# Two decoder layers with gated FFNs, sparse attention, convolution and pooling

A Trainium2 kernel in raw Bass, and a series of changes to it. Each change is traced through the code, then its result is given.

Each of the `DEPTH` passes runs a gated FFN, a mixer (rotary and paged attention, an index branch, a causal convolution and a windowed pool) and a second FFN over `NT` = 264 columns. Weights stream as 156 units a pass through `RAW` = 6 raw slots; the scalar engine writes the rounded part into `w_hi`, the vector engine the remainder into `w_lo`, in `SPLIT` = 3 slots, and the tensor engine multiplies with `three` matmuls per block. Pool forms the FFN products and pool sums and issues the cache loads into `KV` = 4 slots. Order between engines comes from counting semaphores that are never reset, and so does most order between dependent instructions of one engine. `wait` turns a count within a pass into a threshold: `L * SIGNALS[name]`, plus the count, plus the start-up count in `FIRST`.

## The inputs

The reference program's inputs, by name, type and shape:

~~~text
x_prompt: float32 [1, 256, 1024]
x_sample: float32 [8, 1, 1024]
cache_k: float32 [2, 80, 128, 2, 64]
cache_v: float32 [2, 80, 128, 2, 64]
cache_kidx: float32 [2, 80, 128, 64]
state_conv: float32 [2, 8, 30, 256]
state_pool: float32 [2, 8, 15, 256]
page_table: int32 [8, 8]
ffn1_norm_pre: float32 [2, 1024]
ffn1_w_gate: float32 [2, 1024, 2816]
ffn1_w_up: float32 [2, 1024, 2816]
ffn1_w_down: float32 [2, 2816, 1024]
ffn1_norm_post: float32 [2, 1024]
mix_norm_pre: float32 [2, 1024]
w_in: float32 [2, 1024, 1860]
conv_dw: float32 [2, 31, 256]
conv_dw_bias: float32 [2, 256]
conv_ln_gain: float32 [2, 256]
conv_ln_bias: float32 [2, 256]
conv_pw: float32 [2, 256, 256]
pool_w: float32 [2, 4, 64, 64]
pool_scale: float32 [2, 256]
w_out: float32 [2, 1024, 1024]
mix_norm_post: float32 [2, 1024]
ffn2_norm_pre: float32 [2, 1024]
ffn2_w_gate: float32 [2, 1024, 2816]
ffn2_w_up: float32 [2, 1024, 2816]
ffn2_w_down: float32 [2, 2816, 1024]
ffn2_norm_post: float32 [2, 1024]
~~~

## The kernel

This version passes the check below. Parts that the changes do not touch are left out, as marked.

~~~python
from contextlib import ExitStack
import numpy as np
import concourse.bass as bass
from concourse import mybir
F32, F32R, I32 = mybir.dt.float32, mybir.dt.float32r, mybir.dt.int32
AL = mybir.AluOpType
ACT = mybir.ActivationFunctionType
AX = mybir.AxisListType
D, DFF, DEPTH = 1024, 2816, 2
NP, NB = 256, 8
NT = NP + NB
KD, KF = D // 128, DFF // 128
HD, NH, IH = 64, 8, 4
PAGE, NPG = 128, 8
PAST = PAGE * NPG
TOPK_P, TOPK_S = 64, 256
CK, PB = 31, 15
EPS = 1e-6
SCALE = HD ** -0.5
U_FFN = 3 * KF
N_IN, N_OUT = 16, 8
U_MIX = U_FFN
U_FFN2 = U_MIX + N_IN + N_OUT
UNITS = U_FFN2 + U_FFN
RAW, SPLIT, KV = 6, 3, 4
TAIL = 2
PRE1, POST1, PREM, POSTM, PRE2, POST2, PRE1N = (8 * i for i in range(7))
DW = 56
DWB, LNG, LNB, PSC = DW + 2 * CK, DW + 2 * CK + 2, DW + 2 * CK + 4, DW + 2 * CK + 6
NPAR = PSC + 2
C_ID, C_PERM, C_DUP, C_DUPP, C_SWAP, C_ONE = (128 * i for i in range(6))
C_COS = 768
C_SIN = C_COS + NT
C_CNT = C_SIN + NT
C_CA0 = C_CNT + 2 * NT
C_CA1 = C_CA0 + 128
C_WIM = C_CA1 + 256
C_WXM = C_WIM + 32
NCONST = C_WXM + 64
BIG = 1e30
TAKEN = -2e38
SIGNALS = dict(
    w_hi=UNITS, w_lo=UNITS, unit_done=UNITS,
    gs=2 * KF, silu=2 * KF, us=2 * KF, mid=2 * KF, h_hi=2 * KF, h_lo=2 * KF,
    y_done=14, y_out=24, sq_post=24, mm_post=24, rms_post=3, h_new=24,
    x_hi=24, x_lo=24, sq_pre=24, mm_pre=24, rms_pre=3, rstd=3,
    chunk=15, perm=8, rope=8, wi_t=1, wi_mask=1, wi_x=1, wi_w=1, swap=1, lq=1,
    idx_p=4, idx_relu=4, v_t=1, v_nat=1, idx_d=1, idx_dr=1, idx_s=1, idx_x=1,
# ... lines 49 to 51 left out
    o_shi=1, o_slo=1, dg=1,
    tanh=2, glu=2, conv=1, c_sum=1, c_cent=1, c_sq=1, c_var=1, c_rms=1, c_norm=1, c_silu=1,
    c_hi=1, c_lo=1, c_out=1, c_ohi=1, c_olo=1,
    pool_x=1, pool_y=1, pl_hi=1, pl_lo=1, pl_ohi=1, pl_olo=1,
    step=400, pstep=60, astep=40,
)
FIRST = dict(w_hi=2, w_lo=2, x_hi=8, x_lo=8, sq_pre=8, mm_pre=8, rms_pre=1, rstd=1)
def build(nc, xT, wts, par, cst, ptab, kT, vC, kxT, scT, spT,
          yT, okT, ovT, okiT, ocP, ocS, opP, opS):
    ctx = ExitStack()
    with ctx:
        at = [nc.sbuf_base + 64 - nc.sbuf_base % 64]
        def place(name, shape, dt, where=at):
            n = 4 * int(np.prod(shape[1:]))
            t = nc.alloc_sbuf_tensor_at(name, shape, dt, offset=where[0])
            where[0] += -(-n // 64) * 64
            assert where[0] <= nc.sbuf_usable_end, (name, where[0])
            return t
# ... lines 70 to 100 left out
        LA = place("LA", [128, NB, 64], F32)
        LQ = place("LQ", [128, 4, 32], F32)
# ... lines 103 to 112 left out
        X = place("X", [64, PAST + 1], F32, s1)
# ... lines 114 to 117 left out
        wk0 = place("wk0", [128, 128], F32, s2)
        vn = place("vn", [128, 2, 128], F32, s2)
        kiw = place("kiw", [128, NT], F32, s2)
        rd = place("rd", [32, PAST + 1], F32, s2)
        assert s2[0] <= s2_end
        bias_s = place("bias_s", [64, PAST + 1], F32)
        rtmp = place("rtmp", [128, 2, NT], F32)
        wi = place("wi", [128, 2, IH], F32)
        w4 = place("w4", [128, 32], F32)
        wx = place("wx", [32, 64], F32)
        kn = place("kn", [128, 4], F32)
        best = place("best", [128, 8], F32)
        best0 = place("best0", [128, 8], F32)
# ... lines 131 to 151 left out
        xp = place("xp", [128, 2, NT], F32, s_sq)
        pw = place("pw", [128, 2, NT], F32, s_sq)
        pa = place("pa", [128, PB + NP], F32)
        pb = place("pb", [128, PB + NP], F32)
        pl_hi = place("pl_hi", [128, 2, NT], F32R, s_sq)
        pl_lo = place("pl_lo", [128, 2, NT], F32R)
        assert s_kx[0] <= kx_end and s_gs[0] <= gs_end and s_sq[0] <= s_gs0
        PS = ctx.enter_context(nc.psum_tensor("PS", [128, 8, 512], F32))
        sem = {n: ctx.enter_context(nc.semaphore(n)) for n in SIGNALS}
        raw_full = [ctx.enter_context(nc.semaphore(f"raw_full{i}")) for i in range(RAW)]
        kv_full = [ctx.enter_context(nc.semaphore(f"kv_full{i}")) for i in range(KV)]
        setup, inputs, pars_full, kx_full, state_full, stored = (
            ctx.enter_context(nc.semaphore(n))
# ... lines 165 to 169 left out
        def says(name, ins, turns=1):
            made[name] = made.get(name, 0) + turns
            return ins.then_inc(sem[name], 1)
        def counted():
            for name, n in made.items():
                assert SIGNALS[name] == n, (name, n)
            made.clear()
        def wait(e, L, name, k):
            e.wait_ge(sem[name], L * SIGNALS[name] + (k + FIRST.get(name, 0)))
        ffn_loop = (KF - 1) // 3
        @block.sync
        def _(sp):
            for n in range(RAW):
                sp.dma_start(raw[:, n, :], wts[n]).then_inc(raw_full[n], 16)
            total = DEPTH * UNITS + TAIL
            turns = (total - RAW) // RAW
            with sp.Fori(0, turns) as i:
                for j in range(RAW):
                    sp.wait_ge(sem["w_hi"], i * RAW + (j + 1))
                    sp.wait_ge(sem["w_lo"], i * RAW + (j + 1))
                    sp.dma_start(raw[:, j, :], wts[bass.ds(i * RAW + (RAW + j), 1)].rearrange(
                        "a p n -> p (a n)")).then_inc(raw_full[j], 16)
            for n in range(RAW + turns * RAW, total):
                sp.wait_ge(sem["w_hi"], n - RAW + 1)
                sp.wait_ge(sem["w_lo"], n - RAW + 1)
                sp.dma_start(raw[:, n % RAW, :], wts[n]).then_inc(raw_full[n % RAW], 16)
        def raw_ready(e, L, u, i=0):
            e.wait_ge(raw_full[u % RAW], L * (16 * UNITS // RAW) + i * 16 + 16 * (u // RAW + 1))
        def split_free(e, L, u, i=0):
            e.wait_ge(sem["unit_done"], L * UNITS + i * RAW + (u - SPLIT + 1))
        @block.scalar
        def _(act):
            def split(L, u, i=0, turns=1, first=False):
                raw_ready(act, L, u, i)
                if not first:
                    split_free(act, L, u, i)
                says("w_hi", act.activation(w_hi[:, u % SPLIT, :], raw[:, u % RAW, :], ACT.Copy), turns)
            def pre(L, k0, gain):
                for d in range(KD):
                    wait(act, L, "h_new", k0 + d + 1)
                    says("x_hi", act.activation(x_hi[:, d, :], h[:, d, :], ACT.Copy,
                                                scale=pars[:, gain + d:gain + d + 1]))
                    if d >= 4:
                        wait(act, L, "mm_pre", k0 + d - 3)
                    says("sq_pre", act.activation(sq_pre[:, d % 4, :], h[:, d, :], ACT.Square))
                wait(act, L, "mm_pre", k0 + KD)
                says("rms_pre", act.activation(rstd[:, :], PS[:, 7, 0:NT], ACT.Sqrt,
                                               scale=1.0 / D, bias=epsb[:, :]))
            def post(L, n, nxt):
                for d in range(KD):
                    if n == 1:
                        act.wait_ge(sem["unit_done"], L * UNITS + (U_MIX + N_IN + d + 1))
                    elif d < KD - 1:
                        wait(act, L, "y_done", 7 * (n // 2) + d + 1)
                    else:
                        act.wait_ge(sem["unit_done"], L * UNITS + (U_FFN if n == 0 else UNITS))
                    says("y_out", act.activation(y[:, d, :], PS[:, d, 0:NT], ACT.Copy))
                wait(act, L, "mm_post", 8 * n + 8)
                says("rms_post", act.activation(rstd_post[:, :], PS[:, 0, 0:NT], ACT.Sqrt,
                                                scale=1.0 / D, bias=epsb[:, :]))
                pre(L, 8 * n, nxt)
            def ffn(L, u0, f0):
                def silu(f, i=0, turns=1):
                    wait(act, L, "gs", i * 3 + (f0 + f + 1))
                    says("silu", act.activation(gs[:, f % 3, :], gs[:, f % 3, :], ACT.Silu), turns)
                def hi(f, k, i=0, turns=1):
                    wait(act, L, "mid", i * 3 + (f0 + f + 1))
                    out = h_hi[:, k, :] if isinstance(k, int) else h_hi[:, bass.ds(k, 1), :]
                    says("h_hi", act.activation(out, us[:, f % 3, :], ACT.Copy), turns)
                split(L, u0 + 2)
                silu(0)
                split(L, u0 + 3)
                with act.Fori(0, ffn_loop) as i:
                    for f in range(1, 4):
                        split(L, u0 + 2 * f + 2, i, ffn_loop)
                        silu(f, i, ffn_loop)
                        split(L, u0 + 2 * f + 3, i, ffn_loop)
                        hi(f - 1, i * 3 + (f - 1), i, ffn_loop)
                split(L, u0 + 46)
                hi(KF - 1, KF - 1)
                split(L, u0 + 47)
                with act.Fori(0, 3) as i:
                    for k in range(48, 54):
                        split(L, u0 + k, i, 3)
                split(L, u0 + 66)
                split(L, u0 + 67)
            def mixer(L):
                u0 = U_MIX
                def rope_ready():
                    pass
# ... lines 260 to 273 left out
                says("idx_dr", act.activation(rd[:, PAST:], PS[0:32, 6, 0:1], ACT.Relu, scale=SCALE))
                for m in range(9, 13):
                    split(L, u0 + m)
                for c in range(2):
                    wait(act, L, "chunk", 11 + 2 * c)
                    says("tanh", act.activation(cg[:, c, :], cg[:, c, :], ACT.Tanh, scale=0.5))
                    if c == 0:
                        split(L, u0 + 13)
                        split(L, u0 + 14)
                for m in range(15, 18):
                    split(L, u0 + m)
                def exps(j):
                    wait(act, L, "s_masked", j + 1)
                    for a in range(2):
                        for b, (lo, hi) in enumerate(((0, 256), (256, 384))):
                            t = sp_[:, j % 2, a, lo:hi]
                            ins = act.activation(t, t, ACT.Exp, scale=SCALE,
                                                 bias=spm[:, j % 2, 2 * a + b:2 * a + b + 1],
                                                 accum_out=sps[:, j % 2, 2 * a + b:2 * a + b + 1])
                    says("p_exp", ins)
# ... lines 294 to 306 left out
                says("p_sexp", act.activation(psm[:, :], psm[:, :], ACT.Exp, scale=SCALE,
                                              bias=smx[:, 1:2], accum_out=smx[:, 2:3]))
                wait(act, L, "p_st", 1)
                says("p_stc", act.activation(pTs[:, :, :], PS[:, 7, :].rearrange(
                    "p (a b) -> p a b", a=NPG), ACT.Copy))
                wait(act, L, "v_used", NB)
                for q in range(4):
                    ins = act.activation(osb[32 * q:32 * q + 8, :, :], PS[32 * q:32 * q + 8, 2:4, 0:128], ACT.Copy)
# ... lines 315 to 326 left out
                wait(act, L, "c_silu", 1)
                says("c_hi", act.activation(cp_hi[:, :, :], cacc[:, :, :], ACT.Copy))
                wait(act, L, "pool_y", 1)
                says("pl_hi", act.activation(pl_hi[:, :, :], pw[:, :, :], ACT.Copy))
                wait(act, L, "c_out", 1)
                says("c_ohi", act.activation(h_hi[:, 0:2, :], PS[:, 4:6, 0:NT], ACT.Copy))
                act.wait_ge(sem["unit_done"], L * UNITS + (u0 + N_IN))
                for c in range(2):
                    ins = act.activation(h_hi[:, 2 + c, :], PS[:, 6 + c, 0:NT], ACT.Copy,
                                         scale=pars[:, PSC + c:PSC + c + 1])
                says("pl_ohi", ins)
                for m in range(18, 26):
                    split(L, u0 + m)
            act.wait_ge(inputs, 16 * 4)
            act.wait_ge(setup, 1)
            for u in range(2):
                act.wait_ge(raw_full[u], 16)
                act.activation(w_hi[:, u, :], raw[:, u, :], ACT.Copy).then_inc(sem["w_hi"], 1)
            for d in range(KD):
                act.activation(x_hi[:, d, :], h[:, d, :], ACT.Copy,
                               scale=pars[:, PRE1 + d:PRE1 + d + 1]).then_inc(sem["x_hi"], 1)
                if d >= 4:
                    act.wait_ge(sem["mm_pre"], d - 3)
                act.activation(sq_pre[:, d % 4, :], h[:, d, :], ACT.Square).then_inc(sem["sq_pre"], 1)
            act.wait_ge(sem["mm_pre"], KD)
            act.activation(rstd[:, :], PS[:, 7, 0:NT], ACT.Sqrt, scale=1.0 / D,
                           bias=epsb[:, :]).then_inc(sem["rms_pre"], 1)
            with act.Fori(0, DEPTH) as L:
                ffn(L, 0, 0)
# ... lines 356 to 362 left out
        def _(dve):
            tt, ts, stt = dve.tensor_tensor, dve.tensor_scalar, dve.scalar_tensor_tensor
            def split(L, u, i=0, turns=1):
                raw_ready(dve, L, u, i)
                split_free(dve, L, u, i)
                dve.wait_ge(sem["w_hi"], L * UNITS + i * RAW + (u + 1))
                says("w_lo", tt(w_lo[:, u % SPLIT, :], raw[:, u % RAW, :],
                                w_hi[:, u % SPLIT, :].bitcast(F32), AL.subtract), turns)
            def pre_lo(L, k, d, gain):
                wait(dve, L, "x_hi", k + d + 1)
                says("x_lo", stt(x_lo[:, d, :], h[:, d, :], pars[:, gain + d:gain + d + 1],
                                 x_hi[:, d, :].bitcast(F32), AL.mult, AL.subtract))
            def step(L, ins):
                says("step", ins)
                return made["step"]
            def after(L, k):
                wait(dve, L, "step", k)
            def post(L, n, gain, half, nxt):
                for d in range(KD):
                    wait(dve, L, "y_out", 8 * n + d + 1)
                    if d >= 4:
                        wait(dve, L, "mm_post", 8 * n + d - 3)
                    says("sq_post", tt(sq_post[:, d % 4, :], y[:, d, :], y[:, d, :], AL.mult))
                wait(dve, L, "rms_post", n + 1)
                after(L, step(L, dve.reciprocal(rstd_post[:, :], rstd_post[:, :])))
                scaled = []
                for d in range(KD + 2):
                    if d < KD:
                        scaled.append(step(L, stt(y[:, d, :], y[:, d, :], pars[:, gain + d:gain + d + 1],
                                                  rstd_post[:, :], AL.mult, AL.mult)))
                    if 0 < d <= KD:
                        after(L, scaled[d - 1])
                        says("h_new", stt(h[:, d - 1, :], y[:, d - 1, :], half, h[:, d - 1, :],
                                          AL.mult, AL.add))
                    if d > 1:
                        pre_lo(L, 8 * n, d - 2, nxt)
                wait(dve, L, "rms_pre", n + 1)
                says("rstd", dve.reciprocal(rstd[:, :], rstd[:, :]))
            def ffn(L, n, u0, f0):
                def gate(f, i=0, turns=1):
                    dve.wait_ge(sem["unit_done"], L * UNITS + i * RAW + (u0 + 2 * f + 1))
                    if not isinstance(i, int):
                        wait(dve, L, "mid", i * 3 + (f0 + f - 2)) if f0 + f - 2 >= 0 and f > 2 else \
                            wait(dve, L, "mid", i * 3 + (f0 + max(f - 2, 0)))
                    says("gs", tt(gs[:, f % 3, :], PS[:, 2 * (f % 3), 0:NT], rstd[:, :], AL.mult), turns)
                def up(f, i=0, turns=1):
                    dve.wait_ge(sem["unit_done"], L * UNITS + i * RAW + (u0 + 2 * f + 2))
                    wait(dve, L, "h_lo", i * 3 + (f0 + max(f - 2, 0)))
                    says("us", tt(us[:, f % 3, :], PS[:, 2 * (f % 3) + 1, 0:NT], rstd[:, :], AL.mult), turns)
                def lo(f, k, i=0, turns=1):
                    wait(dve, L, "h_hi", i * 3 + (f0 + f + 1))
                    if isinstance(k, int):
                        out, hi = h_lo[:, k, :], h_hi[:, k, :]
                    else:
                        out, hi = h_lo[:, bass.ds(k, 1), :], h_hi[:, bass.ds(k, 1), :]
                    says("h_lo", tt(out, us[:, f % 3, :], hi.bitcast(F32), AL.subtract), turns)
                split(L, u0 + 2)
                wait(dve, L, "rstd", n)
                gate(0)
                split(L, u0 + 3)
                up(0)
                with dve.Fori(0, ffn_loop) as i:
                    for f in range(1, 4):
                        split(L, u0 + 2 * f + 2, i, ffn_loop)
                        gate(f, i, ffn_loop)
                        split(L, u0 + 2 * f + 3, i, ffn_loop)
                        lo(f - 1, i * 3 + (f - 1), i, ffn_loop)
                        up(f, i, ffn_loop)
                split(L, u0 + 46)
                lo(KF - 1, KF - 1)
                split(L, u0 + 47)
                with dve.Fori(0, 3) as i:
                    for k in range(48, 54):
                        split(L, u0 + k, i, 3)
                split(L, u0 + 66)
                split(L, u0 + 67)
            def mixer(L):
                u0 = U_MIX
                perms, ropes = [0], [0]
                def chunk(m, *outs):
                    dve.wait_ge(sem["unit_done"], L * UNITS + (u0 + m + 1))
                    for n, (out, src, by) in enumerate(outs):
                        ins = stt(out, src, by[0], by[1], AL.mult, AL.mult)
                    says("chunk", ins)
                def plain(m, out):
                    chunk(m, (out, PS[:, m % 2, 0:NT], (1.0, rstd[:, :])))
                def rope(x, bank, own=None):
                    perms[0] += 1
                    wait(dve, L, "perm", perms[0])
                    tmp = rtmp[:, ropes[0] % 2, :]
                    if ropes[0] >= 2:
                        wait(dve, L, "rope", ropes[0] - 1)
                    tt(tmp, PS[:, bank, 0:NT], con[:, C_SIN:C_SIN + NT], AL.mult)
                    b = step(L, tt(x, x if own is None else own, con[:, C_COS:C_COS + NT], AL.mult))
                    after(L, b)
                    ropes[0] += 1
                    says("rope", tt(x, x, tmp, AL.add))
                split(L, u0 + 2)
                wait(dve, L, "rstd", 1)
                plain(0, qi[:, 0, :])
                split(L, u0 + 3)
                plain(1, qi[:, 1, :])
                split(L, u0 + 4)
# ... lines 466 to 515 left out
                rope(aq[:, 2, :], 2)
                split(L, u0 + 11)
                half_ = 0.5
                plain_cv = lambda m, c: chunk(m, (cv[:, c, :], PS[:, m % 2, 0:NT], (half_, rstd[:, :])))
                plain_cv(9, 0)
                rope(aq[:, 3, :], 3)
                wait(dve, L, "rope", 8)
                flat = LA[:, :, :].rearrange("p a b -> p (a b)")
                for j in range(4):
                    ins = dve.tensor_copy(flat[0:64, j * NB:j * NB + 456:65], aq[0:64, j, NP:])
                    ins = dve.tensor_copy(flat[64:128, (4 + j) * NB:(4 + j) * NB + 456:65], aq[64:128, j, NP:])
                says("la", ins)
                split(L, u0 + 12)
# ... lines 529 to 531 left out
                def glu(c):
                    wait(dve, L, "tanh", c + 1)
                    if c == 0:
                        dve.wait_ge(state_full, L * 32 + 32)
                    stt(gp[:, c, CK - 1:], cg[:, c, 0:NP], 1.0, cv[:, c, 0:NP], AL.add, AL.mult)
                    says("glu", stt(stc[:, c, :, CK - 1], cg[:, c, NP:], 1.0, cv[:, c, NP:], AL.add, AL.mult))
                glu(0)
                split(L, u0 + 14)
                plain(12, cg[:, 1, :])
                split(L, u0 + 15)
                glu(1)
                for c in range(2):
                    dve.wait_ge(sem["unit_done"], L * UNITS + (u0 + 13 + c + 1))
                    p = PS[:, (13 + c) % 2, 0:NT]
                    tt(pp[:, c, PB:], p[:, 0:NP], rstd[:, 0:NP], AL.mult)
                    tt(stp[:, c, :, PB], p[:, NP:], rstd[:, NP:], AL.mult)
                    says("chunk", tt(xp[:, c, :], p, rstd[:, :], AL.mult))
                    split(L, u0 + 16 + c)
                wait(dve, L, "chunk", 15)
# ... lines 551 to 583 left out
                def norm(j):
                    wait(dve, L, "p_exp", j + 1)
                    after(L, step(L, dve.reciprocal(sps[:, j % 2, :], sps[:, j % 2, :])))
                    for a in range(2):
                        for b, (lo, hi) in enumerate(((0, 256), (256, 384))):
                            t = sp_[:, j % 2, a, lo:hi]
                            ins = ts(t, t, sps[:, j % 2, 2 * a + b:2 * a + b + 1], None, AL.mult)
                    says("p_norm", ins)
# ... lines 592 to 613 left out
                says("p_snorm", ts(psm[:, :], psm[:, :], smx[:, 3:4], None, AL.mult))
                wait(dve, L, "p_snorm", 1)
                says("dg", ts(dg[:, :], con[0:64, C_ID:C_ID + 64], psm[:, PAST:], None, AL.mult))
                wait(dve, L, "o_st", 1)
# ... lines 618 to 664 left out
                for c in range(2):
                    ins = stt(h_lo[:, 2 + c, :], PS[:, 6 + c, 0:NT], pars[:, PSC + c:PSC + c + 1],
                              h_hi[:, 2 + c, :].bitcast(F32), AL.mult, AL.subtract)
                says("pl_olo", ins)
                for m in range(18, 26):
                    split(L, u0 + m)
            for t in (LA, LQ, gp, pp, osb):
                flat = t[:].rearrange("p a b -> p (a b)")
                dve.memset(flat, 0.0)
            dve.memset(epsb[:, :], EPS).then_inc(setup, 1)
            dve.wait_ge(inputs, 16 * 4)
            for u in range(2):
                dve.wait_ge(raw_full[u], 16)
                dve.wait_ge(sem["w_hi"], u + 1)
                tt(w_lo[:, u, :], raw[:, u, :], w_hi[:, u, :].bitcast(F32), AL.subtract).then_inc(sem["w_lo"], 1)
            for d in range(KD):
                dve.wait_ge(sem["x_hi"], d + 1)
                stt(x_lo[:, d, :], h[:, d, :], pars[:, PRE1 + d:PRE1 + d + 1],
                    x_hi[:, d, :].bitcast(F32), AL.mult, AL.subtract).then_inc(sem["x_lo"], 1)
            dve.wait_ge(sem["rms_pre"], 1)
            dve.reciprocal(rstd[:, :], rstd[:, :]).then_inc(sem["rstd"], 1)
            with dve.Fori(0, DEPTH) as L:
                ffn(L, 0, 0, 0)
# ... lines 688 to 697 left out
        def _(pe):
            def three(out, w, cols, hi, lo, start, stop):
                pe.matmul(out, w_hi[:, w, cols], hi, start=start, stop=False)
                pe.matmul(out, w_hi[:, w, cols], lo, start=False, stop=False)
                return pe.matmul(out, w_lo[:, w, cols], hi, start=False, stop=stop)
            def split_ready(L, u, i=0):
                pe.wait_ge(sem["w_lo"], L * UNITS + i * RAW + (u + 1))
            def col(k):
                return slice(128 * k, 128 * k + 128)
            def rows_by_k(out, u, xh, xl, each=None):
                for k in range(KD):
                    if each is not None:
                        each(k)
                    ins = three(out, u % SPLIT, col(k), xh[:, k, :], xl[:, k, :], k == 0, k == KD - 1)
                return ins
            def sums(L, n, sq, name, done, bank, each=None):
                for d in range(KD):
                    wait(pe, L, name, 8 * n + d + 1)
                    says(done, pe.matmul(PS[:, bank, 0:NT], ones, sq[:, d % 4, :],
                                         start=(d == 0), stop=(d == KD - 1)))
            def norms(L, n):
                sums(L, n, sq_post, "sq_post", "mm_post", 0)
                sums(L, n, sq_pre, "sq_pre", "mm_pre", 7)
            def ffn(L, n, u0, f0):
                def gate_up(f, i=0, turns=1, each=None):
                    for part in range(2):
                        u = u0 + 2 * f + part
                        split_ready(L, u, i)
                        if not isinstance(i, int):
                            wait(pe, L, ("gs", "us")[part], i * 3 + (f0 + max(f - 2, 0)))
                        ins = rows_by_k(PS[:, 2 * (f % 3) + part, 0:NT], u, x_hi, x_lo,
                                        each if part == 0 else None)
                        says("unit_done", ins, turns)
                def down(k, at_k, i=0, turns=1, order=range(KD), before={}, start=False, stop=False):
                    u = u0 + 2 * KF + k
                    split_ready(L, u, i)
                    wait(pe, L, "h_lo", i * 6 + (f0 + k + 1))
                    hi, lo = (t[:, at_k, :] if isinstance(at_k, int) else t[:, bass.ds(at_k, 1), :]
                              for t in (h_hi, h_lo))
                    for d in order:
                        if d in before:
                            wait(pe, L, "us", before[d])
                        ins = three(PS[:, d, 0:NT], u % SPLIT, col(d), hi, lo, start, stop)
                        if stop and d < KD - 1:
                            says("y_done", ins)
                    says("unit_done", ins, turns)
                gate_up(0, each=lambda k: wait(pe, L, "x_lo", 8 * (n - 1) + k + 1))
                with pe.Fori(0, ffn_loop) as i:
                    for f in range(1, 4):
                        gate_up(f, i, ffn_loop)
                down(0, 0, order=(6, 7, 2, 3, 4, 5, 0, 1), start=True,
                     before={2: f0 + 20, 4: f0 + 21, 0: f0 + 22})
                with pe.Fori(0, 3) as i:
                    for k in range(1, 7):
                        down(k, i * 6 + k, i, 3)
                for k in range(19, KF):
                    down(k, k, stop=(k == KF - 1))
            def mixer(L):
                u0 = U_MIX
                def unit(m, each=None):
                    split_ready(L, u0 + m)
                    if m >= 2:
                        wait(pe, L, "chunk", m - 1)
                    says("unit_done", rows_by_k(PS[:, m % 2, 0:NT], u0 + m, x_hi, x_lo, each))
                def perm(m, x, bank, which=C_PERM):
                    wait(pe, L, "chunk", m + 1)
                    return pe.matmul(PS[:, bank, 0:NT], con[:, which:which + 128], x, start=True, stop=True)
                unit(0, each=lambda k: wait(pe, L, "x_lo", k + 1))
                unit(1)
                unit(2)
# ... lines 768 to 776 left out
                says("perm", perm(3, ak[:, :], 7))
                wait(pe, L, "rope", 1)
                wait(pe, L, "wi_mask", 1)
                says("wi_x", pe.matmul(PS[0:32, 2, 0:64], w4[:, :], con[:, C_ONE:C_ONE + 64], start=True, stop=True))
                wait(pe, L, "rope", 2)
                for c in range(2):
                    ins = pe.matmul(PS[:, 3, NB * c:NB * c + NB], con[:, C_SWAP:C_SWAP + 128], qi[:, c, NP:],
                                    start=True, stop=True)
                says("swap", ins)
                unit(5)
                wait(pe, L, "rope", 3)
                wait(pe, L, "wi_w", 1)
                for hf in range(2):
# ... lines 790 to 793 left out
                    says("idx_p", ins)
                wait(pe, L, "rope", 4)
                for hf in range(2):
                    rows = slice(64 * hf, 64 * hf + 64)
# ... lines 798 to 806 left out
                says("perm", perm(5, aq[:, 0, :], 2))
                pe.wait_ge(kx_full, L * (16 * NB * NPG) + 16 * NB * NPG)
                for c in range(2):
                    wait(pe, L, "idx_relu", c + 1)
# ... lines 811 to 824 left out
                unit(8)
                wait(pe, L, "rope", 5)
                says("perm", perm(7, aq[:, 2, :], 2))
                unit(9)
# ... lines 829 to 832 left out
                def scores(j):
                    if j == 0:
                        wait(pe, L, "rope", 8)
                        wait(pe, L, "idx_x", 1)
                    if j >= 2:
# ... lines 838 to 872 left out
                for b in range(NB):
                    pe.wait_ge(kv_full[b % KV], L * 512 + 128 * (b // KV + 1))
                    for c in range(2):
                        ins = pe.matmul(PS[0:64, 4 + c, :], LA[:, b, :], kv[:, b % KV, 512 * c:512 * c + 512],
                                        start=(b == 0), stop=(b == NB - 1))
                    says("k_used", ins)
                for b in range(NB):
                    ins = pe.matmul(PS[0:64, 6, 0:1], LA[:, b, :], ak[:, NP + b:NP + b + 1],
                                    start=(b == 0), stop=(b == NB - 1))
                says("s_s", ins)
                wait(pe, L, "dg", 1)
                wait(pe, L, "o_lo", 3)
                pe.matmul(PS[:, 0, 0:64], ones[0:64, :], dg[:, :], start=True, stop=True)
                for c in range(NPG):
                    ins = pe.transpose(PS[:, 7, 64 * c:64 * c + 64], psm[:, 128 * c:128 * c + 128], ident[0:64, 0:64])
                says("p_st", ins)
                wait(pe, L, "p_stc", 1)
                for b in range(NB):
                    pe.wait_ge(kv_full[b % KV], L * 512 + 256 + 128 * (b // KV + 1))
                    q = 32 * (b % 4)
                    for c in range(NPG):
                        ins = pe.matmul(PS[q:q + 8, 2 + b // 4, 0:128], pTs[:, c, b::8],
                                        kv[:, b % KV, 128 * c:128 * c + 128], start=(c == 0), stop=(c == NPG - 1))
# ... lines 896 to 924 left out
                wait(pe, L, "c_olo", 1)
                wait(pe, L, "pl_olo", 1)
                for o in range(KD):
                    split_ready(L, u0 + N_IN + o)
# ... lines 929 to 931 left out
            for d in range(KD):
                pe.wait_ge(sem["sq_pre"], d + 1)
                pe.matmul(PS[:, 7, 0:NT], ones, sq_pre[:, d % 4, :], start=(d == 0),
                          stop=(d == KD - 1)).then_inc(sem["mm_pre"], 1)
            with pe.Fori(0, DEPTH) as L:
                ffn(L, 0, 0, 0)
# ... lines 938 to 944 left out
        def _(pool):
            def pstep(L, ins):
                says("pstep", ins)
                wait(pool, L, "pstep", made["pstep"])
            def ffn(L, f0):
                def mid(f, i=0, turns=1):
                    wait(pool, L, "silu", i * 3 + (f0 + f + 1))
                    wait(pool, L, "us", i * 3 + (f0 + f + 1))
                    says("mid", pool.tensor_tensor(us[:, f % 3, :], gs[:, f % 3, :], us[:, f % 3, :], AL.mult), turns)
                mid(0)
                with pool.Fori(0, ffn_loop) as i:
                    for f in range(1, 4):
                        mid(f, i, ffn_loop)
            def page(n):
                return pool.value_load(tab[0:1, bass.ds(n, 1)], min_val=0, max_val=kT.shape[1] - 1)
            def cache(L, b, src, free=None):
                with pool.Fori(0, NPG) as g:
                    if free is not None:
                        wait(pool, L, *free)
                    pg = page(g + b * NPG)
                    pool.dma_start(kv[:, b % KV, bass.ds(g * PAGE, PAGE)],
                                   src[bass.ds(L, 1), bass.ds(pg, 1)].rearrange("a b p n -> (a b p) n")) \
                        .then_inc(kv_full[b % KV], 16)
            pool.dma_start(h[:, :, :], xT).then_inc(inputs, 16)
            pool.dma_start(pars[:, :], par[0]).then_inc(inputs, 16)
            pool.dma_start(con[:, :], cst).then_inc(inputs, 16)
            pool.dma_start(tab[:, :], ptab).then_inc(inputs, 16)
            pool.wait_ge(inputs, 64)
            pool.wait_ge(setup, 1)
            with pool.Fori(0, DEPTH) as L:
                pool.dma_start(stc[:, :, :, 0:CK - 1], scT[bass.ds(L, 1)].rearrange("a p c b k -> p (a c) b k")) \
# ... lines 976 to 989 left out
                out = lambda t: t[bass.ds(L, 1)].rearrange("a p n -> (a p) n")
                wait(pool, L, "rope", 4)
                pool.dma_start(out(okT), ak[:, :]).then_inc(stored, 16)
                pool.dma_start(out(ovT), av[:, :]).then_inc(stored, 16)
                pool.dma_start(out(okiT), ki[0:64, :]).then_inc(stored, 16)
                out4 = lambda t: t[bass.ds(L, 1)].rearrange("a p c b k -> p (a c) b k")
                wait(pool, L, "glu", 2)
                pool.dma_start(ocP[bass.ds(L, 1)].rearrange("a p c k -> p (a c) k"), gp[:, :, NP:]).then_inc(stored, 16)
                pool.dma_start(out4(ocS), stc[:, :, :, 1:]).then_inc(stored, 16)
                wait(pool, L, "pool_x", 1)
                pool.dma_start(opP[bass.ds(L, 1)].rearrange("a p c k -> p (a c) k"), pp[:, :, NP:]).then_inc(stored, 16)
                pool.dma_start(out4(opS), stp[:, :, :, 1:]).then_inc(stored, 16)
                add = lambda o, a, b: pool.tensor_tensor(o, a, b, AL.add)
                pstep(L, add(pa[:, 0:270], pp[:, 0, 0:270], pp[:, 0, 1:271]))
                add(pw[64:128, 0, 0:NP], pa[64:128, 12:12 + NP], pa[64:128, 14:14 + NP])
                pstep(L, pool.tensor_copy(pw[0:64, 0, 0:NP], pa[0:64, 14:14 + NP]))
                pstep(L, add(pa[:, 0:270], pp[:, 1, 0:270], pp[:, 1, 1:271]))
                pstep(L, add(pb[:, 0:268], pa[:, 0:268], pa[:, 2:270]))
                pstep(L, add(pa[:, 0:264], pb[:, 0:264], pb[:, 4:268]))
                add(pw[64:128, 1, 0:NP], pa[64:128, 0:NP], pa[64:128, 8:8 + NP])
                pstep(L, pool.tensor_copy(pw[0:64, 1, 0:NP], pa[0:64, 8:8 + NP]))
                pstep(L, pool.tensor_tensor(pw[:, :, :], pw[:, :, :],
                                            con[:, C_CNT:C_CNT + 2 * NT].rearrange("p (a b) -> p a b", a=2), AL.mult))
                says("pool_y", pool.tensor_tensor(pw[:, :, :], pw[:, :, :], xp[:, :, :], AL.subtract))
                for b in range(KV, NB):
                    cache(L, b, kT, ("k_used", b - KV + 1))
                for b in range(KV):
                    cache(L, b, vC, ("k_used", KV + b + 1))
                for b in range(KV, NB):
                    cache(L, b, vC, ("v_used", b - KV + 1))
                pool.wait_ge(stored, L * 112 + 112)
                ffn(L, KF)
                wait(pool, L, "x_lo", 24)
                pool.dma_start(pars[:, :], par[bass.ds(L + 1, 1)].rearrange("a p n -> (a p) n")).then_inc(pars_full, 16)
                pool.wait_ge(pars_full, L * 16 + 16)
                pool.sem_inc(sem["pstep"], SIGNALS["pstep"] - made["pstep"])
                made["pstep"] = SIGNALS["pstep"]
            counted()
            pool.dma_start(yT, h[:, :, :]).then_inc(stored, 16)
            pool.wait_ge(stored, DEPTH * 112 + 16)
def _units(w):
    k, n = w.shape[0] // 128, w.shape[1] // 128
    return w.reshape(k, 128, n, 128).transpose(2, 1, 0, 3).reshape(n, 128, k * 128)
# ... lines 1033 to 1065 left out
def kernel(**inputs):
# ... lines 1067 to 1119 left out
    args = [nc.dram_tensor("in_" + n, v.shape, mybir.dt.from_np(v.dtype), kind="ExternalInput").ap()
            for n, v in arrays.items()]
    args += [nc.dram_tensor("out_" + n, s, F32, kind="ExternalOutput").ap() for n, s in outs.items()]
# ... lines 1123 to 1137 left out
~~~

## The check

Each version is built for the chip and then run in the instruction-level simulator with its race detector on. The run must end, and the outputs must be finite and agree with the reference within bounds. A version can fail by a data race (a PSUM bank conflict among them), a semaphore race, a deadlock, NaN or inf, wrong values, a read of memory that it has not written, or a refusal by the build. The simulator fills memory that was never written with NaN and refuses most reads of bytes that still belong to an earlier tile.

## Change 1, to the kernel above

~~~diff
--- before.py
+++ after.py
@@ -277,11 +277,10 @@
                 for c in range(2):
                     wait(act, L, "chunk", 11 + 2 * c)
                     says("tanh", act.activation(cg[:, c, :], cg[:, c, :], ACT.Tanh, scale=0.5))
-                    if c == 0:
-                        split(L, u0 + 13)
-                        split(L, u0 + 14)
-                for m in range(15, 18):
-                    split(L, u0 + m)
+                    split(L, u0 + 13 + c)
+                split(L, u0 + 15)
+                split(L, u0 + 16)
+                split(L, u0 + 17)
                 def exps(j):
                     wait(act, L, "s_masked", j + 1)
                     for a in range(2):
@@ -519,7 +518,6 @@
                 plain_cv = lambda m, c: chunk(m, (cv[:, c, :], PS[:, m % 2, 0:NT], (half_, rstd[:, :])))
                 plain_cv(9, 0)
                 rope(aq[:, 3, :], 3)
-                wait(dve, L, "rope", 8)
                 flat = LA[:, :, :].rearrange("p a b -> p (a b)")
                 for j in range(4):
                     ins = dve.tensor_copy(flat[0:64, j * NB:j * NB + 456:65], aq[0:64, j, NP:])
~~~

On the scalar engine the split of unit `u0 + 14` moves behind the second `tanh`, and on the vector engine the wait for `rope` 8 ahead of the `LA` copies is removed. Two things are to be checked: whether `chunk` 13 can be raised without the scalar engine's split of unit `u0 + 14`, and whether the `LA` copies read `aq[:, 3, :]` only after the last `rope` add has written it.

On the vector engine `plain(12, cg[:, 1, :])` raises `chunk` 13. Ahead of it stands `split(L, u0 + 14)`, whose wait on `w_hi` for `u + 1` needs the scalar engine's split of unit `u0 + 14`. That split now follows `wait(act, L, "chunk", 11 + 2 * c)` at `c` = 1, a wait for `chunk` 13. Each engine waits for the other, so `chunk` 13 cannot be raised.

The `LA` copies come before `glu(0)` and that split, so their fault is met first. `rope(aq[:, 3, :], 3)` ends in `says("rope", tt(x, x, tmp, AL.add))`, and the `after(L, b)` ahead of the add covers the products, not the add. Six copies for `j` 0 to 2 follow, then the copy of `aq[0:64, j, NP:]` at `j` = 3 reads what the add wrote, with no semaphore between them: a data race. The Trainium skill's page "VectorE: DVE Perf Modes" reports that one intervening instruction removes the stale read, so a chip may well read the right values here, though the rule that asks for a semaphore is broken; the circle would hang a chip.

Verdict: it fails with a data race.

Result: the version failed with a data race.

~~~text
RaceCondition: Single-core race (core 0)
READ(aq_79) without proper synchronization with prior op WRITE(aq_79) which is DVE instruction #250, but this READ is only synchronized with DVE instructions through #249.
Prior Instruction I-1769 : DVE TensorTensor wait:S[step]>=R[DVE_tmp_1766] out=[dt.float32@aq_79_set+792:[[1056, 128], [1, 264]]] in=[dt.float32@aq_79_set+792:[[1056, 128], [1, 264]], dt.float32@rtmp_91_set+264:[[528, 128], [1, 264]]] op=AluOpType.add  update:S[rope]++1
Current Instruction I-1776 : DVE TensorCopy out=[dt.float32@LA_70_set+24:[[512, 64], [65, 8]]] in=[dt.float32@aq_79_set+1048:[[1056, 64], [1, 8]]] 
~~~

## Change 2, to the kernel above

This one passes the check and is taken as given; some later changes start from it.

~~~diff
--- before.py
+++ after.py
@@ -196,7 +196,7 @@
         def raw_ready(e, L, u, i=0):
             e.wait_ge(raw_full[u % RAW], L * (16 * UNITS // RAW) + i * 16 + 16 * (u // RAW + 1))
         def split_free(e, L, u, i=0):
-            e.wait_ge(sem["unit_done"], L * UNITS + i * RAW + (u - SPLIT + 1))
+            wait(e, L, "unit_done", i * RAW + (u - SPLIT + 1))
         @block.scalar
         def _(act):
             def split(L, u, i=0, turns=1, first=False):
@@ -218,11 +218,11 @@
             def post(L, n, nxt):
                 for d in range(KD):
                     if n == 1:
-                        act.wait_ge(sem["unit_done"], L * UNITS + (U_MIX + N_IN + d + 1))
+                        wait(act, L, "unit_done", U_MIX + N_IN + d + 1)
                     elif d < KD - 1:
                         wait(act, L, "y_done", 7 * (n // 2) + d + 1)
                     else:
-                        act.wait_ge(sem["unit_done"], L * UNITS + (U_FFN if n == 0 else UNITS))
+                        wait(act, L, "unit_done", U_FFN if n == 0 else UNITS)
                     says("y_out", act.activation(y[:, d, :], PS[:, d, 0:NT], ACT.Copy))
                 wait(act, L, "mm_post", 8 * n + 8)
                 says("rms_post", act.activation(rstd_post[:, :], PS[:, 0, 0:NT], ACT.Sqrt,
@@ -330,7 +330,7 @@
                 says("pl_hi", act.activation(pl_hi[:, :, :], pw[:, :, :], ACT.Copy))
                 wait(act, L, "c_out", 1)
                 says("c_ohi", act.activation(h_hi[:, 0:2, :], PS[:, 4:6, 0:NT], ACT.Copy))
-                act.wait_ge(sem["unit_done"], L * UNITS + (u0 + N_IN))
+                wait(act, L, "unit_done", u0 + N_IN)
                 for c in range(2):
                     ins = act.activation(h_hi[:, 2 + c, :], PS[:, 6 + c, 0:NT], ACT.Copy,
                                          scale=pars[:, PSC + c:PSC + c + 1])
@@ -406,7 +406,7 @@
                             wait(dve, L, "mid", i * 3 + (f0 + max(f - 2, 0)))
                     says("gs", tt(gs[:, f % 3, :], PS[:, 2 * (f % 3), 0:NT], rstd[:, :], AL.mult), turns)
                 def up(f, i=0, turns=1):
-                    dve.wait_ge(sem["unit_done"], L * UNITS + i * RAW + (u0 + 2 * f + 2))
+                    wait(dve, L, "unit_done", i * RAW + (u0 + 2 * f + 2))
                     wait(dve, L, "h_lo", i * 3 + (f0 + max(f - 2, 0)))
                     says("us", tt(us[:, f % 3, :], PS[:, 2 * (f % 3) + 1, 0:NT], rstd[:, :], AL.mult), turns)
                 def lo(f, k, i=0, turns=1):
~~~

## Change 3, on top of change 2

~~~diff
--- before.py
+++ after.py
@@ -37,6 +37,7 @@
 C_WIM = C_CA1 + 256
 C_WXM = C_WIM + 32
 NCONST = C_WXM + 64
+DBG = 1
 BIG = 1e30
 TAKEN = -2e38
 SIGNALS = dict(
@@ -55,7 +56,8 @@
     pool_x=1, pool_y=1, pl_hi=1, pl_lo=1, pl_ohi=1, pl_olo=1,
     step=400, pstep=60, astep=40,
 )
-FIRST = dict(w_hi=2, w_lo=2, x_hi=8, x_lo=8, sq_pre=8, mm_pre=8, rms_pre=1, rstd=1)
+FIRST = dict(w_hi=2, w_lo=2, x_hi=8, x_lo=8, sq_pre=8, mm_pre=8, rms_pre=1, rstd=1,
+             unit_done=1, gs=1, us=1, mid=1, h_lo=1)
 def build(nc, xT, wts, par, cst, ptab, kT, vC, kxT, scT, spT,
           yT, okT, ovT, okiT, ocP, ocS, opP, opS):
     ctx = ExitStack()
@@ -155,6 +157,7 @@
         pb = place("pb", [128, PB + NP], F32)
         pl_hi = place("pl_hi", [128, 2, NT], F32R, s_sq)
         pl_lo = place("pl_lo", [128, 2, NT], F32R)
+        if DBG: print("SBUF end", at[0], nc.sbuf_usable_end)
         assert s_kx[0] <= kx_end and s_gs[0] <= gs_end and s_sq[0] <= s_gs0
         PS = ctx.enter_context(nc.psum_tensor("PS", [128, 8, 512], F32))
         sem = {n: ctx.enter_context(nc.semaphore(n)) for n in SIGNALS}
@@ -222,7 +225,7 @@
                     elif d < KD - 1:
                         wait(act, L, "y_done", 7 * (n // 2) + d + 1)
                     else:
-                        wait(act, L, "unit_done", U_FFN if n == 0 else UNITS)
+                        act.wait_ge(sem["unit_done"], L * UNITS + (U_FFN if n == 0 else UNITS))
                     says("y_out", act.activation(y[:, d, :], PS[:, d, 0:NT], ACT.Copy))
                 wait(act, L, "mm_post", 8 * n + 8)
                 says("rms_post", act.activation(rstd_post[:, :], PS[:, 0, 0:NT], ACT.Sqrt,
@@ -400,7 +403,7 @@
                 says("rstd", dve.reciprocal(rstd[:, :], rstd[:, :]))
             def ffn(L, n, u0, f0):
                 def gate(f, i=0, turns=1):
-                    dve.wait_ge(sem["unit_done"], L * UNITS + i * RAW + (u0 + 2 * f + 1))
+                    wait(dve, L, "unit_done", i * RAW + (u0 + 2 * f + 1))
                     if not isinstance(i, int):
                         wait(dve, L, "mid", i * 3 + (f0 + f - 2)) if f0 + f - 2 >= 0 and f > 2 else \
                             wait(dve, L, "mid", i * 3 + (f0 + max(f - 2, 0)))
@@ -440,7 +443,7 @@
                 u0 = U_MIX
                 perms, ropes = [0], [0]
                 def chunk(m, *outs):
-                    dve.wait_ge(sem["unit_done"], L * UNITS + (u0 + m + 1))
+                    wait(dve, L, "unit_done", u0 + m + 1)
                     for n, (out, src, by) in enumerate(outs):
                         ins = stt(out, src, by[0], by[1], AL.mult, AL.mult)
                     says("chunk", ins)
@@ -541,7 +544,7 @@
                 split(L, u0 + 15)
                 glu(1)
                 for c in range(2):
-                    dve.wait_ge(sem["unit_done"], L * UNITS + (u0 + 13 + c + 1))
+                    wait(dve, L, "unit_done", u0 + 13 + c + 1)
                     p = PS[:, (13 + c) % 2, 0:NT]
                     tt(pp[:, c, PB:], p[:, 0:NP], rstd[:, 0:NP], AL.mult)
                     tt(stp[:, c, :, PB], p[:, NP:], rstd[:, NP:], AL.mult)
@@ -668,9 +671,9 @@
                 says("pl_olo", ins)
                 for m in range(18, 26):
                     split(L, u0 + m)
-            for t in (LA, LQ, gp, pp, osb):
+            for t, name in ((LA, "unit_done"), (LQ, "gs"), (gp, "us"), (pp, "mid"), (osb, "h_lo")):
                 flat = t[:].rearrange("p a b -> p (a b)")
-                dve.memset(flat, 0.0)
+                dve.memset(flat, 0.0).then_inc(sem[name], 1)
             dve.memset(epsb[:, :], EPS).then_inc(setup, 1)
             dve.wait_ge(inputs, 16 * 4)
             for u in range(2):
~~~

Five start-up memsets now each increment one of `unit_done`, `gs`, `us`, `mid` and `h_lo`, `FIRST` gains matching entries, several `unit_done` waits change form, and a debug print is added. Two things are to be checked: whether the `unit_done` wait for the last `d` in `post` holds until `PS[:, 7, 0:NT]` is complete, and whether the memset increments are ordered against other engines' increments of `unit_done` and `mid`.

The `LA` memset adds one to `unit_done` before any unit, so `n` finished units read as `n + 1`. In `post` after an FFN, banks 0 to 6 are copied after one `y_done` each; for `d` = 7 there is only `act.wait_ge(sem["unit_done"], L * UNITS + (U_FFN if n == 0 else UNITS))`, which is 66 for `n` = 0 in the first pass. The memset and units 0 to 64 already make 66, while unit 65 is the last `down`. `y_done` 7 covers its matmuls through `d` = 6. Its three matmuls into `PS[:, 7, 0:NT]` stay unordered against the scalar engine's copy of that bank. The Trainium skill's page "PSUM — Partial Sum Buffer" says that two engines on one bank and quadrant at once raise an error and corrupt reads.

The increments themselves are ordered. The tensor engine's first unit waits for `w_lo`, which the vector engine raises behind the memsets in its strict FIFO queue. Pool waits for `setup`, raised by the `epsb` memset after the five. The fault is the wait that is one unit short.

Verdict: it fails with a data race.

Result: the version failed with a data race.

~~~text
PsumBankConflict: PSUM bank conflict (core 0): Activation READ(PS) and the earlier PE WRITE(PS) both use PSUM bank 7, partitions 0-31, and nothing orders them: the earlier instruction is PE instruction #1592 and engine Activation is only synchronized with PE instructions through #1589. Two engines may not access one 2048-byte PSUM bank within the same 32-partition quadrant at the same time, reads included and whether or not their bytes overlap (here partitions 0-127 on PE and 0-127 on Activation): the bank is one single-ported RAM per partition and the hardware does not arbitrate. On trn2 the NEFF runs to completion and NRT reports TRAINIUM_NC_ERROR_TYPE_PSUM_COLLISION (NRT_EXEC_COMPLETED_WITH_ERR, code 1004), a colliding read can return corrupted data and a colliding Activation or DVE write is mostly dropped; measured for every pairing of a PE write, an Activation read or write and a DVE read or write in one block, clean across quadrants and across banks. Order the two with a semaphore wait, or put them on different banks. (neuron-cc's scheduler fences such pairs, in a pass concourse does not run; Tile serializes the accesses to each PSUM bank.)
[cut]
~~~

## Change 4, to the kernel above

~~~diff
--- before.py
+++ after.py
@@ -121,7 +121,7 @@
         rd = place("rd", [32, PAST + 1], F32, s2)
         assert s2[0] <= s2_end
         bias_s = place("bias_s", [64, PAST + 1], F32)
-        rtmp = place("rtmp", [128, 2, NT], F32)
+        rtmp = place("rtmp", [128, NT], F32)
         wi = place("wi", [128, 2, IH], F32)
         w4 = place("w4", [128, 32], F32)
         wx = place("wx", [32, 64], F32)
@@ -277,11 +277,10 @@
                 for c in range(2):
                     wait(act, L, "chunk", 11 + 2 * c)
                     says("tanh", act.activation(cg[:, c, :], cg[:, c, :], ACT.Tanh, scale=0.5))
-                    if c == 0:
-                        split(L, u0 + 13)
-                        split(L, u0 + 14)
-                for m in range(15, 18):
-                    split(L, u0 + m)
+                    split(L, u0 + 13 + c)
+                split(L, u0 + 15)
+                split(L, u0 + 16)
+                split(L, u0 + 17)
                 def exps(j):
                     wait(act, L, "s_masked", j + 1)
                     for a in range(2):
@@ -449,14 +448,11 @@
                 def rope(x, bank, own=None):
                     perms[0] += 1
                     wait(dve, L, "perm", perms[0])
-                    tmp = rtmp[:, ropes[0] % 2, :]
-                    if ropes[0] >= 2:
-                        wait(dve, L, "rope", ropes[0] - 1)
-                    tt(tmp, PS[:, bank, 0:NT], con[:, C_SIN:C_SIN + NT], AL.mult)
+                    a = step(L, tt(rtmp[:, :], PS[:, bank, 0:NT], con[:, C_SIN:C_SIN + NT], AL.mult))
                     b = step(L, tt(x, x if own is None else own, con[:, C_COS:C_COS + NT], AL.mult))
                     after(L, b)
                     ropes[0] += 1
-                    says("rope", tt(x, x, tmp, AL.add))
+                    says("rope", tt(x, x, rtmp[:, :], AL.add))
                 split(L, u0 + 2)
                 wait(dve, L, "rstd", 1)
                 plain(0, qi[:, 0, :])
@@ -519,7 +515,6 @@
                 plain_cv = lambda m, c: chunk(m, (cv[:, c, :], PS[:, m % 2, 0:NT], (half_, rstd[:, :])))
                 plain_cv(9, 0)
                 rope(aq[:, 3, :], 3)
-                wait(dve, L, "rope", 8)
                 flat = LA[:, :, :].rearrange("p a b -> p (a b)")
                 for j in range(4):
                     ins = dve.tensor_copy(flat[0:64, j * NB:j * NB + 456:65], aq[0:64, j, NP:])
@@ -880,12 +875,13 @@
                     ins = pe.matmul(PS[0:64, 6, 0:1], LA[:, b, :], ak[:, NP + b:NP + b + 1],
                                     start=(b == 0), stop=(b == NB - 1))
                 says("s_s", ins)
+                wait(pe, L, "p_snorm", 1)
+                for c in range(NPG):
+                    ins = pe.transpose(PS[:, 7, 64 * c:64 * c + 64], psm[:, 128 * c:128 * c + 128], ident[0:64, 0:64])
+                says("p_st", ins)
                 wait(pe, L, "dg", 1)
                 wait(pe, L, "o_lo", 3)
                 pe.matmul(PS[:, 0, 0:64], ones[0:64, :], dg[:, :], start=True, stop=True)
-                for c in range(NPG):
-                    ins = pe.transpose(PS[:, 7, 64 * c:64 * c + 64], psm[:, 128 * c:128 * c + 128], ident[0:64, 0:64])
-                says("p_st", ins)
                 wait(pe, L, "p_stc", 1)
                 for b in range(NB):
                     pe.wait_ge(kv_full[b % KV], L * 512 + 256 + 128 * (b // KV + 1))
@@ -957,10 +953,8 @@
                         mid(f, i, ffn_loop)
             def page(n):
                 return pool.value_load(tab[0:1, bass.ds(n, 1)], min_val=0, max_val=kT.shape[1] - 1)
-            def cache(L, b, src, free=None):
+            def cache(L, b, src):
                 with pool.Fori(0, NPG) as g:
-                    if free is not None:
-                        wait(pool, L, *free)
                     pg = page(g + b * NPG)
                     pool.dma_start(kv[:, b % KV, bass.ds(g * PAGE, PAGE)],
                                    src[bass.ds(L, 1), bass.ds(pg, 1)].rearrange("a b p n -> (a b p) n")) \
@@ -1001,23 +995,27 @@
                 pool.dma_start(out4(opS), stp[:, :, :, 1:]).then_inc(stored, 16)
                 add = lambda o, a, b: pool.tensor_tensor(o, a, b, AL.add)
                 pstep(L, add(pa[:, 0:270], pp[:, 0, 0:270], pp[:, 0, 1:271]))
-                add(pw[64:128, 0, 0:NP], pa[64:128, 12:12 + NP], pa[64:128, 14:14 + NP])
-                pstep(L, pool.tensor_copy(pw[0:64, 0, 0:NP], pa[0:64, 14:14 + NP]))
+                pool.tensor_copy(pw[0:64, 0, 0:NP], pa[0:64, 14:14 + NP])
+                pstep(L, add(pw[64:128, 0, 0:NP], pa[64:128, 12:12 + NP], pa[64:128, 14:14 + NP]))
                 pstep(L, add(pa[:, 0:270], pp[:, 1, 0:270], pp[:, 1, 1:271]))
                 pstep(L, add(pb[:, 0:268], pa[:, 0:268], pa[:, 2:270]))
                 pstep(L, add(pa[:, 0:264], pb[:, 0:264], pb[:, 4:268]))
-                add(pw[64:128, 1, 0:NP], pa[64:128, 0:NP], pa[64:128, 8:8 + NP])
-                pstep(L, pool.tensor_copy(pw[0:64, 1, 0:NP], pa[0:64, 8:8 + NP]))
+                pool.tensor_copy(pw[0:64, 1, 0:NP], pa[0:64, 8:8 + NP])
+                pstep(L, add(pw[64:128, 1, 0:NP], pa[64:128, 0:NP], pa[64:128, 8:8 + NP]))
                 pstep(L, pool.tensor_tensor(pw[:, :, :], pw[:, :, :],
                                             con[:, C_CNT:C_CNT + 2 * NT].rearrange("p (a b) -> p a b", a=2), AL.mult))
                 says("pool_y", pool.tensor_tensor(pw[:, :, :], pw[:, :, :], xp[:, :, :], AL.subtract))
                 for b in range(KV, NB):
-                    cache(L, b, kT, ("k_used", b - KV + 1))
+                    wait(pool, L, "k_used", b - KV + 1)
+                    cache(L, b, kT)
                 for b in range(KV):
-                    cache(L, b, vC, ("k_used", KV + b + 1))
+                    wait(pool, L, "k_used", KV + b + 1)
+                    cache(L, b, vC)
                 for b in range(KV, NB):
-                    cache(L, b, vC, ("v_used", b - KV + 1))
+                    wait(pool, L, "v_used", b - KV + 1)
+                    cache(L, b, vC)
                 pool.wait_ge(stored, L * 112 + 112)
+                wait(pool, L, "pl_olo", 1)
                 ffn(L, KF)
                 wait(pool, L, "x_lo", 24)
                 pool.dma_start(pars[:, :], par[bass.ds(L + 1, 1)].rearrange("a p n -> (a p) n")).then_inc(pars_full, 16)
~~~

The change makes `rtmp` a single buffer, reorders scalar-engine splits, the `psm` transposes and Pool operations, hoists the cache waits, drops the `rope` 8 wait and adds a `pl_olo` wait. Two things are to be checked: whether `chunk` 13 can be raised without the scalar engine's split of unit `u0 + 14`, and whether the `LA` copies read `aq[:, 3, :]` only after its `rope` add has finished.

`chunk` 13 is raised by `plain(12, cg[:, 1, :])`, behind the vector engine's `split(L, u0 + 14)`, which needs `w_hi` of that unit. `split(L, u0 + 13 + c)` at `c` = 1 puts the scalar engine's half behind its wait for `chunk` 13, so the two engines block each other.

The add of `rope(aq[:, 3, :], 3)` raises only `rope`. With the wait gone, the `LA` copies at `j` = 3 read `aq[:, 3, :]` with no semaphore after the add.

Both faults lie at or after the eighth `rope` call; `rtmp` breaks sooner. Every call now writes the one `rtmp[:, :]` and ends in an add that reads it. `after(L, b)` stands ahead of the add and covers the two products. The next call's write of `rtmp` waits for `perm` alone. `swap` reads both parts of `qi` after `rope` 2, so the first two calls rotate `qi`, and even the later perm of `ak` is issued ahead of `wait(pe, L, "rope", 1)`. The second call overwrites `rtmp` unordered against the first call's add: a data race.

Verdict: it fails with a data race.

Result: the version failed with a data race.

~~~text
RaceCondition: Single-core race (core 0)
WRITE(rtmp_91) without proper synchronization with prior op READ(rtmp_91) which is DVE instruction #192, but this WRITE is only synchronized with DVE instructions through #191.
Prior Instruction I-1580 : DVE TensorTensor wait:S[step]>=R[DVE_tmp_1577] out=[dt.float32@qi_77_set:[[528, 128], [1, 264]]] in=[dt.float32@qi_77_set:[[528, 128], [1, 264]], dt.float32@rtmp_91_set:[[264, 128], [1, 264]]] op=AluOpType.add  update:S[rope]++1
Current Instruction I-1584 : DVE TensorTensor wait:S[perm]>=R[DVE_tmp_1581] out=[dt.float32@rtmp_91_set:[[264, 128], [1, 264]]] in=[dt.float32@PS_set+1536:[[4096, 128], [1, 264]], dt.float32@con_65_set+1032:[[2304, 128], [1, 264]]] op=AluOpType.mult  update:S[step]++1
~~~

## Change 5, on top of change 2

~~~diff
--- before.py
+++ after.py
@@ -55,7 +55,8 @@
     pool_x=1, pool_y=1, pl_hi=1, pl_lo=1, pl_ohi=1, pl_olo=1,
     step=400, pstep=60, astep=40,
 )
-FIRST = dict(w_hi=2, w_lo=2, x_hi=8, x_lo=8, sq_pre=8, mm_pre=8, rms_pre=1, rstd=1)
+FIRST = dict(w_hi=2, w_lo=2, x_hi=8, x_lo=8, sq_pre=8, mm_pre=8, rms_pre=1, rstd=1,
+             unit_done=1, gs=1, us=1, mid=1, h_lo=1)
 def build(nc, xT, wts, par, cst, ptab, kT, vC, kxT, scT, spT,
           yT, okT, ovT, okiT, ocP, ocS, opP, opS):
     ctx = ExitStack()
@@ -400,7 +401,7 @@
                 says("rstd", dve.reciprocal(rstd[:, :], rstd[:, :]))
             def ffn(L, n, u0, f0):
                 def gate(f, i=0, turns=1):
-                    dve.wait_ge(sem["unit_done"], L * UNITS + i * RAW + (u0 + 2 * f + 1))
+                    wait(dve, L, "unit_done", i * RAW + (u0 + 2 * f + 1))
                     if not isinstance(i, int):
                         wait(dve, L, "mid", i * 3 + (f0 + f - 2)) if f0 + f - 2 >= 0 and f > 2 else \
                             wait(dve, L, "mid", i * 3 + (f0 + max(f - 2, 0)))
@@ -440,7 +441,7 @@
                 u0 = U_MIX
                 perms, ropes = [0], [0]
                 def chunk(m, *outs):
-                    dve.wait_ge(sem["unit_done"], L * UNITS + (u0 + m + 1))
+                    wait(dve, L, "unit_done", u0 + m + 1)
                     for n, (out, src, by) in enumerate(outs):
                         ins = stt(out, src, by[0], by[1], AL.mult, AL.mult)
                     says("chunk", ins)
@@ -541,7 +542,7 @@
                 split(L, u0 + 15)
                 glu(1)
                 for c in range(2):
-                    dve.wait_ge(sem["unit_done"], L * UNITS + (u0 + 13 + c + 1))
+                    wait(dve, L, "unit_done", u0 + 13 + c + 1)
                     p = PS[:, (13 + c) % 2, 0:NT]
                     tt(pp[:, c, PB:], p[:, 0:NP], rstd[:, 0:NP], AL.mult)
                     tt(stp[:, c, :, PB], p[:, NP:], rstd[:, NP:], AL.mult)
@@ -668,9 +669,9 @@
                 says("pl_olo", ins)
                 for m in range(18, 26):
                     split(L, u0 + m)
-            for t in (LA, LQ, gp, pp, osb):
+            for t, name in ((LA, "unit_done"), (LQ, "gs"), (gp, "us"), (pp, "mid"), (osb, "h_lo")):
                 flat = t[:].rearrange("p a b -> p (a b)")
-                dve.memset(flat, 0.0)
+                dve.memset(flat, 0.0).then_inc(sem[name], 1)
             dve.memset(epsb[:, :], EPS).then_inc(setup, 1)
             dve.wait_ge(inputs, 16 * 4)
             for u in range(2):
~~~

Five start-up memsets now each increment one of `unit_done`, `gs`, `us`, `mid` and `h_lo`, `FIRST` gains a one for each, and three direct `unit_done` waits become calls to `wait`. Two things are to be checked: whether every wait on these five semaphores includes the extra count, and whether the memset increments of `unit_done` and `mid` are ordered before the first increments by the tensor engine and Pool.

`wait` adds `FIRST.get(name, 0)`, now 1 for the five names. The printed waits on `unit_done` stand in `split_free`, `post`, the scalar engine's mixer, `gate`, `up`, `chunk` and the loop over units 13 and 14, and all now call `wait`. `gs` is awaited in `silu` and `gate_up`; `us` in `gate_up`, `down` and Pool's `mid`; `mid` in `hi` and `gate`; `h_lo` in `up` and `down`; all through `wait`. The memsets run once, ahead of `dve.Fori(0, DEPTH)`, and `SIGNALS` is unchanged, so a wait for `k` units in pass `L` asks for `L * 156 + k + 1`, which `k` units and the memset give.

The tensor engine's first increment follows `split_ready`, a wait for `w_lo` 1, which the vector engine raises behind the memsets in its strict FIFO queue. Pool passes `pool.wait_ge(setup, 1)` before its loop, and `setup` comes from the `epsb` memset, after the `pp` memset that raises `mid`. `gs`, `us` and `h_lo` are raised by the vector engine alone, so all five counts are ordered.

Verdict: it passes the check.

Result: the version passed the check.

## Change 6, on top of change 5

~~~diff
--- before.py
+++ after.py
@@ -197,7 +197,7 @@
         def raw_ready(e, L, u, i=0):
             e.wait_ge(raw_full[u % RAW], L * (16 * UNITS // RAW) + i * 16 + 16 * (u // RAW + 1))
         def split_free(e, L, u, i=0):
-            wait(e, L, "unit_done", i * RAW + (u - SPLIT + 1))
+            e.wait_ge(sem["unit_done"], L * UNITS + i * RAW + (u - SPLIT + 1))
         @block.scalar
         def _(act):
             def split(L, u, i=0, turns=1, first=False):
~~~

The wait in `split_free` goes from the helper `wait` to a direct `wait_ge` on `unit_done` with the threshold written out. Two things are to be checked: whether the scalar engine overwrites `w_hi[:, u % SPLIT, :]` only after the matmuls of unit `u - SPLIT` have finished, and whether the vector engine overwrites `w_lo[:, u % SPLIT, :]` only after those same matmuls.

The `LA` memset puts one count on `unit_done` before any unit, so `n` finished units read as `n + 1`. `split_free` now asks for `u - SPLIT + 1`, which the memset and `u - SPLIT` units satisfy while unit `u - SPLIT` still runs. On the scalar engine the split of unit 3 is covered by `silu(0)`, since `gs` comes from `gate(0)`, which waited for unit 0. The split of unit 4 writes `w_hi[:, 1, :]` at threshold 2, met by the memset and unit 0. Unit 1 reads that slot in sixteen of its 24 matmuls, and the scalar engine has waited for nothing beyond unit 0. The overwrite races with those reads.

The vector engine's split of unit 4 is safe, because `up(0)` ahead of it waited for unit 1 through `wait`. That cover ends with the `gate` and `up` calls: `split(L, u0 + 47)` asks for 45, met by the memset and units 0 to 43, while unit 44 reads `w_lo[:, 2, :]`. This second fault comes 43 units later, so the one on `w_hi` is met first.

Verdict: it fails with a data race.

Result: the version failed with a data race.

~~~text
RaceCondition: Single-core race (core 0)
WRITE(w_hi_50) without proper synchronization with prior op READ(w_hi_50) which is PE instruction #34, but this WRITE is only synchronized with PE instructions through #32.
Prior Instruction I-3120 :  PE Matmult out=[dt.float32@PS_set+512:[[4096, 128], [1, 264]]] in=[dt.float32r@x_lo_54_set:[[2112, 128], [1, 264]], dt.float32r@w_hi_50_set+1024:[[3072, 128], [1, 128]]] start_tensor_calc=False stop_tensor_calc=False tile_size=(128, 128) tile_position=(0, 0) 
Current Instruction I-287 : ACT Activation wait:S[unit_done]>=R[Activation_tmp_284] out=[dt.float32r@w_hi_50_set+1024:[[3072, 128], [1, 1024]]] in=[dt.float32@raw_49_set+4096:[[6144, 128], [1, 1024]], 0, 1, 0] func=ActivationFunctionType.Copy  update:S[w_hi]++1
~~~

## Change 7, to the kernel above

~~~diff
--- before.py
+++ after.py
@@ -1006,18 +1006,26 @@
                 pstep(L, add(pa[:, 0:270], pp[:, 1, 0:270], pp[:, 1, 1:271]))
                 pstep(L, add(pb[:, 0:268], pa[:, 0:268], pa[:, 2:270]))
                 pstep(L, add(pa[:, 0:264], pb[:, 0:264], pb[:, 4:268]))
-                add(pw[64:128, 1, 0:NP], pa[64:128, 0:NP], pa[64:128, 8:8 + NP])
-                pstep(L, pool.tensor_copy(pw[0:64, 1, 0:NP], pa[0:64, 8:8 + NP]))
+                pool.tensor_copy(pw[0:64, 1, 0:NP], pa[0:64, 8:8 + NP])
+                pstep(L, add(pw[64:128, 1, 0:NP], pa[64:128, 0:NP], pa[64:128, 8:8 + NP]))
                 pstep(L, pool.tensor_tensor(pw[:, :, :], pw[:, :, :],
                                             con[:, C_CNT:C_CNT + 2 * NT].rearrange("p (a b) -> p a b", a=2), AL.mult))
                 says("pool_y", pool.tensor_tensor(pw[:, :, :], pw[:, :, :], xp[:, :, :], AL.subtract))
                 for b in range(KV, NB):
-                    cache(L, b, kT, ("k_used", b - KV + 1))
+                    wait(pool, L, "k_used", b - KV + 1)
+                    pool.wait_ge(setup, 1)
+                    cache(L, b, kT)
                 for b in range(KV):
-                    cache(L, b, vC, ("k_used", KV + b + 1))
+                    wait(pool, L, "k_used", KV + b + 1)
+                    pool.wait_ge(setup, 1)
+                    cache(L, b, vC)
                 for b in range(KV, NB):
-                    cache(L, b, vC, ("v_used", b - KV + 1))
+                    wait(pool, L, "v_used", b - KV + 1)
+                    pool.wait_ge(setup, 1)
+                    cache(L, b, vC)
                 pool.wait_ge(stored, L * 112 + 112)
+                wait(pool, L, "pl_olo", 1)
+                pool.wait_ge(setup, 1)
                 ffn(L, KF)
                 wait(pool, L, "x_lo", 24)
                 pool.dma_start(pars[:, :], par[bass.ds(L + 1, 1)].rearrange("a p n -> (a p) n")).then_inc(pars_full, 16)
~~~

On Pool, two `pw` writes swap places, the `k_used` and `v_used` waits move out of the loop in `cache`, and waits on `setup` and `pl_olo` are added. Two things are to be checked: whether one wait ahead of each `cache` call covers all its page loads into the `kv` slot, and whether `pl_olo` can be raised without anything Pool does after its new wait.

The thresholds moved out of `cache`, `k_used` at `b - KV + 1` or `KV + b + 1` and `v_used` at `b - KV + 1`, do not contain `g`. All eight turns waited for one value, and a count never falls, so a single wait ahead of the loop covers the eight loads into `kv[:, b % KV, ...]`. Each fill still adds 8 × 16 = 128 to `kv_full`.

`pl_olo` needs `pool_y` and the cache loads, and these stand ahead of the new wait in Pool's program. After it comes `ffn(L, KF)`, whose `mid(0)` needs `us` 23 from the second FFN. The tensor engine passes `wait(pe, L, "pl_olo", 1)` before the output units that precede that FFN, so no circle arises. `setup` was met before the loop.

Of the swapped `pw` writes, the copy fills partitions 0 to 63 and the add 64 to 127. `pstep` now follows the add. By the Trainium skill's page "GPSIMD Engine Reference", an instruction completes when all eight cores are done and each core finishes its share before its next instruction, so Pool's wait for the add's increment covers the copy too, and the multiply finds the copied rows written.

Verdict: it passes the check.

Result: the version passed the check.
